# A change to a kernel

A Trainium2 kernel in Tile. Each change is traced through the code before it is run; then its result is given, and at the end why.

## The inputs

From the reference program:

~~~python
D_MODEL = 2048
BATCH = 1
SEQ = 512
DEPTH = 2
CHUNK = 64
N_MIXERS = 2
Q_BLOCK = 128
MLA_HEADS = 16
QK_NOPE = 128
QK_ROPE = 64
V_HEAD = 128
Q_LORA = 512
KV_LORA = 512
ROPE_THETA = 10000.0
MLA_QK = QK_NOPE + QK_ROPE
MLA_WIDTH = MLA_HEADS * V_HEAD
MLA_IN = Q_LORA + KV_LORA + QK_ROPE + MLA_WIDTH
ML_HEADS = 8
ML_QK = 128
ML_V = 256
ML_QK_WIDTH = ML_HEADS * ML_QK
ML_WIDTH = ML_HEADS * ML_V
CONV_W = 4
ML_IN = 2 * ML_QK_WIDTH + 2 * ML_WIDTH + 2 * ML_HEADS + ML_WIDTH
ALPHA = (2 * DEPTH) ** 0.25
BETA = (8 * DEPTH) ** -0.25
EPS = 1e-6
kernel_name = 'hybrid_mla_mlstm_deepnorm'
_drawn_inputs = setup_inputs
def setup_inputs(seed: int = 0) -> dict:
    key = jax.random.key(seed)
    ks = jax.random.split(key, 20)
    n_a = (DEPTH + N_MIXERS - 1) // N_MIXERS
    n_b = DEPTH // N_MIXERS
    def nrm(k, shape, scale):
        return jax.random.normal(k, shape, jnp.float32) * scale
    x = nrm(ks[0], (BATCH, SEQ, D_MODEL), 1.0)
    offsets = jax.random.randint(ks[1], (BATCH, 1), 0, 4096, dtype=jnp.int32)
    positions = offsets + jnp.arange(SEQ, dtype=jnp.int32)[None, :]
    mla_w_in = nrm(ks[2], (n_a, D_MODEL, MLA_IN), D_MODEL ** -0.5)
    mla_q_norm = 1.0 + nrm(ks[3], (n_a, Q_LORA), 0.02)
    mla_w_qb = nrm(ks[4], (n_a, Q_LORA, MLA_HEADS * MLA_QK), Q_LORA ** -0.5)
    mla_kv_norm = 1.0 + nrm(ks[5], (n_a, KV_LORA), 0.02)
    mla_w_kvb = nrm(ks[6], (n_a, KV_LORA, MLA_HEADS * (QK_NOPE + V_HEAD)), KV_LORA ** -0.5)
    mla_w_out = nrm(ks[7], (n_a, MLA_WIDTH, D_MODEL), BETA * MLA_WIDTH ** -0.5)
    ml_w_in = nrm(ks[8], (n_b, D_MODEL, ML_IN), D_MODEL ** -0.5)
    ml_conv_w = nrm(ks[9], (n_b, CONV_W, 2 * ML_QK_WIDTH), CONV_W ** -0.5)
    ml_conv_b = nrm(ks[10], (n_b, 2 * ML_QK_WIDTH), 0.02)
    i_bias = nrm(ks[11], (n_b, ML_HEADS), 0.1)
    f_bias = jnp.linspace(3.0, 6.0, ML_HEADS, dtype=jnp.float32)[None, :] + nrm(ks[12], (n_b, ML_HEADS), 0.1)
    ml_gate_b = jnp.concatenate([i_bias, f_bias], axis=-1)
    ml_head_norm = 1.0 + nrm(ks[13], (n_b, ML_WIDTH), 0.02)
    ml_w_out = nrm(ks[14], (n_b, ML_WIDTH, D_MODEL), BETA * ML_WIDTH ** -0.5)
    ln_w = 1.0 + nrm(ks[15], (DEPTH, D_MODEL), 0.02)
    ln_b = nrm(ks[16], (DEPTH, D_MODEL), 0.02)
    return {'x': x, 'positions': positions,
            'mla_w_in': mla_w_in, 'mla_q_norm': mla_q_norm, 'mla_w_qb': mla_w_qb,
            'mla_kv_norm': mla_kv_norm, 'mla_w_kvb': mla_w_kvb, 'mla_w_out': mla_w_out,
            'ml_w_in': ml_w_in, 'ml_conv_w': ml_conv_w, 'ml_conv_b': ml_conv_b,
            'ml_gate_b': ml_gate_b, 'ml_head_norm': ml_head_norm, 'ml_w_out': ml_w_out,
            'ln_w': ln_w, 'ln_b': ln_b}
def setup_inputs(seed=0):
    import zlib
    import numpy as np
    out = dict(_drawn_inputs(seed))
    spreads = {}
    factors = {'mla_q_norm': 8.0, 'mla_kv_norm': 8.0, 'ml_conv_b': 8.0, 'ml_head_norm': 8.0}
    for name, (base, spread) in spreads.items():
        noise = np.random.default_rng([zlib.crc32(name.encode()), seed]).standard_normal(out[name].shape)
        drawn = base * np.exp(spread * noise) if base else spread * noise
        out[name] = __import__('jax').numpy.asarray(drawn.astype(out[name].dtype))
    for name, factor in factors.items():
        out[name] = (out[name] * factor).astype(out[name].dtype)
    return out
~~~

## The kernel

This version passes the check below.

~~~python
import math
from contextlib import ExitStack
import concourse.bass as bass
import concourse.tile as tile
from concourse import mybir
from concourse._compat import with_exitstack
from concourse.masks import make_identity
F32 = mybir.dt.float32
F32R = mybir.dt.float32r
I32 = mybir.dt.int32
AF = mybir.ActivationFunctionType
ALU = mybir.AluOpType
AX = mybir.AxisListType
P = 128
D_MODEL = 2048
SEQ = 512
KT = D_MODEL // P
NTB = SEQ // P
EPS = 1e-6
ALPHA = 4.0 ** 0.25
H0 = 16
NOPE = 128
ROPE = 64
LORA = 512
QK = NOPE + ROPE
Z0 = 2 * LORA + ROPE
H1 = 8
DK = 128
DV = 256
O_K = H1 * DK
O_V = 2 * H1 * DK
O_O = O_V + H1 * DV
O_G = O_O + H1 * DV
O_Z = O_G + 2 * H1
N_H, N_V, N_T, N_E, N_E2 = 56, 12, 14, 3, 3
N_RAW, N_HL = 2, 3
MAGIC = 12582912.0
TWO_PI = 2.0 * math.pi
def _pieces(value, bits):
    out = []
    for b in bits:
        e = math.floor(math.log2(value)) - b + 1
        p = math.floor(value / 2.0 ** e) * 2.0 ** e
        out.append(p)
        value -= p
    return out + [value]
class Task:
    def __init__(self, gen, ready):
        self.gen, self.ready, self.done = gen, ready, False
class Ahead:
    def __init__(self, makers, ahead):
        self.makers, self.ahead, self.items = makers, ahead, []
    def __len__(self):
        return len(self.makers)
    def __getitem__(self, i):
        while len(self.items) < min(i + 1 + self.ahead, len(self.makers)):
            self.items.append(self.makers[len(self.items)]())
        return self.items[i]
class Kern:
    def __init__(self, ctx, tc):
        self.tc, self.nc = tc, tc.nc
        pool = lambda name, **kw: ctx.enter_context(tc.tile_pool(name=name, bufs=1, **kw))
        self.const = pool("const")
        self.wp = pool("wp")
        self.sb = pool("sb")
        self.psp = pool("psp", space=bass.MemoryType.PSUM)
        self.dram = pool("dram", space=bass.MemoryType.DRAM)
        self.n = 0
        self.clk = 0.0
        self.width = 2
        self.queue, self.active = [], []
    def add(self, gen, delay=0.0):
        t = Task(gen, self.clk + delay)
        self.queue.append(t)
        return t
    def _run(self, t):
        try:
            t.ready = next(t.gen) + self.clk
        except StopIteration:
            t.done = True
            self.active.remove(t)
    def tick(self):
        while True:
            while self.queue and len(self.active) < self.width and self.queue[0].ready <= self.clk:
                self.active.append(self.queue.pop(0))
            due = [t for t in self.active if t.ready <= self.clk]
            if not due:
                return
            self._run(min(due, key=lambda t: t.ready))
    def finish(self, t):
        while not t.done:
            if t not in self.active and len(self.active) < self.width:
                self.active.append(self.queue.pop(0))
                continue
            self._run(t if t in self.active else self.active[0])
    def name(self, s):
        self.n += 1
        return f"{s}{self.n}"
    def h(self, dt=F32):
        return self.sb.tile([P, SEQ], dt, tag="h", bufs=N_H, name=self.name("h"))
    def v(self, dt=F32):
        return self.sb.tile([P, 516], dt, tag="v", bufs=N_V, name=self.name("v"))
    def t(self, dt=F32):
        return self.sb.tile([P, SEQ], dt, tag="t", bufs=N_T, name=self.name("t"))
    def e(self, dt=F32):
        return self.sb.tile([P, SEQ], dt, tag="e", bufs=N_E, name=self.name("e"))
    def e2(self):
        return self.sb.tile([P, 256], F32, tag="e2", bufs=N_E2, name=self.name("e2"))
    def acc(self):
        return self.psp.tile([P, SEQ], F32, tag="acc", bufs=4, name=self.name("acc"))
    def ps(self):
        return self.psp.tile([P, SEQ], F32, tag="ps", bufs=4, name=self.name("ps"))
    def small(self, w=1, bufs=8):
        return self.const.tile([P, w], F32, tag=f"s{w}", bufs=bufs, name=self.name("s"))
    def split(self, src, hi, lo):
        self.nc.scalar.copy(hi, src)
        self.nc.vector.tensor_tensor(lo, src, hi.bitcast(F32), op=ALU.subtract)
    def weights(self, src):
        shape = list(src.shape)
        n = math.prod(shape[1:])
        raw = self.wp.tile([P, 1024], F32, tag="raw", bufs=N_RAW, name=self.name("raw"))
        hi = self.wp.tile([P, 1024], F32R, tag="whi", bufs=N_HL, name=self.name("whi"))
        lo = self.wp.tile([P, 1024], F32R, tag="wlo", bufs=N_HL, name=self.name("wlo"))
        if len(shape) == 3:
            view = lambda a: a[:, :n].rearrange("p (k c) -> p k c", k=shape[1])
            self.nc.sync.dma_start(view(raw), src)
        else:
            view = lambda a: a[:, :n].rearrange("p (k h c) -> p k h c", k=shape[1], h=shape[2])
            r = view(raw)
            for k in range(shape[1]):
                self.nc.sync.dma_start(r[:, k], src[:, k])
        self.split(raw[:, :n], hi[:, :n], lo[:, :n])
        return view(hi), view(lo)
    def mm(self, out, lhsT, rhs, start, stop):
        self.nc.tensor.matmul(out, lhsT, rhs, start=start, stop=stop)
        self.clk += math.prod(rhs.shape[1:]) / 2400.0
    def mm3(self, out, a, b, start, stop):
        self.mm(out, a[0], b[0], start, False)
        self.mm(out, a[0], b[1], False, False)
        self.mm(out, a[1], b[0], False, stop)
    def gemm_b(self, w, row0, col0, x, ncol=2, kts=4):
        nk = len(x)
        out = [self.acc() for _ in range(ncol)]
        for k0 in range(0, nk, kts):
            src = w[row0 + k0 * P : row0 + (k0 + kts) * P, col0 : col0 + ncol * P]
            wh, wl = self.weights(src.rearrange("(k p) c -> p k c", p=P))
            for j in range(ncol):
                js = slice(j * P, (j + 1) * P)
                for k in range(kts):
                    kk = k0 + k
                    self.mm3(out[j], (wh[:, k, js], wl[:, k, js]), x[kk], kk == 0, kk == nk - 1)
                    if k % 2:
                        self.tick()
        return out
    def gemm_a(self, w, col0, x, toks, last=1):
        nk = len(x)
        out = {tb: self.acc() for tb in toks}
        units = []
        for k0 in range(0, nk, 2):
            src = w[k0 * P : (k0 + 2) * P, col0 : col0 + 512]
            wh, wl = self.weights(src.rearrange("(k p) c -> p k c", p=P))
            units += [(k0 + k, x[k0 + k], (wh[:, k], wl[:, k])) for k in range(2)]
            if nk - 2 * last <= k0 < nk - 2:
                continue
            for i, tb in enumerate(toks):
                s = slice(tb * P, (tb + 1) * P)
                for kk, (xh, xl), wk in units:
                    self.mm3(out[tb], (xh[:, s], xl[:, s]), wk, kk == 0, kk == nk - 1)
                self.tick()
            units = []
        return out
    def rsqrt_small(self, a, w=1):
        nc = self.nc
        y = self.small(w)
        nc.gpsimd.tensor_tensor(y, a, self.mhalf[:, :w], op=ALU.pow)
        return self.newton(y, a, self.small(w), nc.vector)
    def newton(self, y, a, t, eng):
        eng.tensor_tensor(t, y, y, op=ALU.mult)
        eng.tensor_tensor(t, t, a, op=ALU.mult)
        eng.tensor_scalar(t, t, -0.5, 1.5, ALU.mult, ALU.add)
        eng.tensor_tensor(y, y, t, op=ALU.mult)
        return y
    def constants(self):
        nc = self.nc
        c = self.const
        self.ident = c.tile([P, P], F32, name="ident")
        make_identity(nc, self.ident)
        self.ones = c.tile([P, P], F32, name="ones")
        nc.gpsimd.memset(self.ones, 1.0)
        self.mhalf = c.tile([P, 4], F32, name="mhalf")
        nc.gpsimd.memset(self.mhalf, -0.5)
        self.half_pi = c.tile([P, 1], F32, name="half_pi")
        nc.gpsimd.memset(self.half_pi, math.pi / 2)
        warm = c.tile([P, 1], F32, name="warm")
        nc.scalar.copy(warm, self.half_pi)
    def params(self, rope_c, q_norm, kv_norm, conv_w, conv_b, head_norm, gate_b, ln_w, ln_b):
        nc = self.nc
        c = self.const
        self.rope_c = c.tile([P, 2], F32, name="rope_c")
        nc.gpsimd.dma_start(self.rope_c, rope_c)
        rows = self.e()
        loads = [(conv_w[0].rearrange("j (c p) -> (j c) p", p=P), 64), (conv_b[0].rearrange("(c p) -> c p", p=P), 16),
                 (head_norm[0].rearrange("(c p) -> c p", p=P), 16), (ln_w[0].rearrange("(c p) -> c p", p=P), 16),
                 (ln_b[0].rearrange("(c p) -> c p", p=P), 16)]
        r0 = 0
        for src, n in loads:
            nc.gpsimd.dma_start(rows[r0 : r0 + n, 0:P], src)
            r0 += n
        nc.gpsimd.dma_start(rows[0:4, P : 2 * P], q_norm[0].rearrange("(c p) -> c p", p=P))
        nc.gpsimd.dma_start(rows[4:8, P : 2 * P], kv_norm[0].rearrange("(c p) -> c p", p=P))
        tp = self.ps()
        nc.tensor.transpose(tp[:, 0:P], rows[:, 0:P], self.ident)
        nc.tensor.transpose(tp[:, P : P + 8], rows[0:8, P : 2 * P], self.ident[0:8, 0:8])
        par = c.tile([P, P + 8], F32, name="par")
        nc.vector.tensor_copy(par, tp[:, : P + 8])
        self.conv_w = lambda j, ct: par[:, j * 16 + ct : j * 16 + ct + 1]
        self.conv_b = lambda ct: par[:, 64 + ct : 65 + ct]
        self.head_norm = lambda vt: par[:, 80 + vt : 81 + vt]
        self.lnw0 = lambda kt: par[:, 96 + kt : 97 + kt]
        self.lnb0 = lambda kt: par[:, 112 + kt : 113 + kt]
        self.q_norm = lambda j: par[:, 128 + j : 129 + j]
        self.kv_norm = lambda j: par[:, 132 + j : 133 + j]
        self.gate_b = c.tile([P, 1], F32, name="gate_b")
        nc.gpsimd.dma_start(self.gate_b[64:72, :], gate_b[0, 0:H1].rearrange("(h o) -> h o", o=1))
        nc.gpsimd.dma_start(self.gate_b[96:104, :], gate_b[0, H1 : 2 * H1].rearrange("(h o) -> h o", o=1))
    def rope_tables(self, positions):
        nc, V = self.nc, self.nc.vector
        pi = self.e(I32)
        nc.gpsimd.dma_start(pi, positions[0:1, :].broadcast_to([P, SEQ]))
        x, q, cos, sin = self.e(), self.e(), self.v()[:, :SEQ], self.v()[:, :SEQ]
        V.tensor_copy(x, pi)
        V.tensor_scalar(x, x, self.rope_c[:, 0:1], None, ALU.mult)
        big = _pieces(TWO_PI * 4096.0, (12, 12))
        two = _pieces(TWO_PI, (12, 12))
        q1 = self.e()
        def rounded(out, scale):
            V.tensor_scalar(out, x, scale, MAGIC, ALU.mult, ALU.add)
            V.tensor_scalar(out, out, MAGIC, None, ALU.subtract)
        def less(k, c):
            V.scalar_tensor_tensor(x, k, -c, x, op0=ALU.mult, op1=ALU.add)
        rounded(q1, 1.0 / (TWO_PI * 4096.0))
        less(q1, big[0])
        less(q1, big[1])
        rounded(q, 1.0 / TWO_PI)
        for c in two:
            less(q, c)
        less(q1, big[2])
        V.tensor_scalar(x, x, 3.1415925, -3.1415925, ALU.min, ALU.max)
        nc.scalar.activation(sin, x, AF.Sin, scale=self.rope_c[:, 1:2])
        V.scalar_tensor_tensor(q, x, -1.0, x, op0=ALU.mult, op1=ALU.max)
        nc.scalar.activation(cos, q, AF.Sin, bias=self.half_pi[:, 0:1], scale=-1.0)
        self.cos, self.sin = cos, sin
    def rope(self, src, n):
        nc = self.nc
        a, b, s = self.e(), self.e(), self.e()
        nc.vector.tensor_tensor(b[:n], src, self.sin[:n], op=ALU.mult)
        for r in range(0, n, 32):
            nc.gpsimd.dma_start(s[r ^ 32 : (r ^ 32) + 32], b[r : r + 32])
        nc.vector.tensor_tensor(a[:n], src, self.cos[:n], op=ALU.mult)
        nc.vector.tensor_tensor(a[:n], a[:n], s[:n], op=ALU.add)
        return a
    def load_x(self, x):
        nc = self.nc
        def get(kt):
            st = self.t()
            s3 = st.rearrange("p (b c) -> p b c", c=P)
            nc.scalar.dma_start(s3, x[0, :, kt * P : (kt + 1) * P].rearrange("(b p) c -> p b c", p=P))
            tp = self.ps()
            for tb in range(NTB):
                nc.tensor.transpose(tp[:, tb * P : (tb + 1) * P], s3[:, tb], self.ident)
            hi, lo = self.h(F32R), self.h(F32R)
            self.split(tp, hi, lo)
            return hi, lo
        return get
    def rmsnorm_t(self, psums, w, alloc, out):
        nc = self.nc
        c = [self.t() for _ in range(4)]
        for j in range(4):
            nc.scalar.copy(c[j], psums[j])
        s = None
        for j in range(4):
            sq = self.e()
            nc.scalar.activation(sq, c[j], AF.Square)
            if s is not None:
                nc.vector.tensor_tensor(sq, sq, s, op=ALU.add)
            s = sq
        yield 6.0
        tot = self.ps()
        self.mm(tot, self.ones, s, True, True)
        a, y = self.e(), self.e()
        nc.vector.tensor_scalar(a, tot, 1.0 / LORA, EPS, ALU.mult, ALU.add)
        nc.scalar.sqrt(y, a)
        nc.vector.reciprocal(y, y)
        self.newton(y, a, self.e(), nc.vector)
        for j in range(4):
            nc.vector.scalar_tensor_tensor(c[j], c[j], w(j), y, op0=ALU.mult, op1=ALU.mult)
            hi, lo = alloc(), alloc()
            self.split(c[j], hi, lo)
            out.append((hi, lo))
    def silu_t(self, ps, out):
        nc = self.nc
        y = self.e()
        nc.scalar.activation(y, ps, AF.Exp, scale=-1.0)
        nc.vector.tensor_scalar(y, y, 1.0, None, ALU.add)
        nc.vector.reciprocal(y, y)
        nc.vector.tensor_tensor(out, ps, y, op=ALU.mult)
    def mla(self, x, positions, w_in, w_qb, w_kvb, load_params):
        nc = self.nc
        get = self.load_x(x)
        xT = []
        def lora(col0, first):
            ps = [self.acc() for _ in range(4)]
            for k0 in range(0, KT, 2):
                src = w_in[k0 * P : (k0 + 2) * P, col0 : col0 + LORA]
                wh, wl = self.weights(src.rearrange("(k p) c -> p k c", p=P))
                if first:
                    xT.append(get(k0))
                    xT.append(get(k0 + 1))
                steps = [(j, k) for j in range(4) for k in range(2)]
                if first and k0 < KT - 2:
                    steps.sort(key=lambda a: a[1])
                for j, k in steps:
                    js = slice(j * P, (j + 1) * P)
                    self.mm3(ps[j], (wh[:, k, js], wl[:, k, js]), xT[k0 + k], k0 + k == 0, k0 + k == KT - 1)
                self.tick()
            return ps
        ckv, cq = [], []
        c_ps = lora(LORA, True)
        load_params()
        norms = [self.add(self.rmsnorm_t(c_ps, self.kv_norm, lambda: self.v(F32R)[:, :SEQ], ckv))]
        c_ps = lora(0, False)
        norms.append(self.add(self.rmsnorm_t(c_ps, self.q_norm, lambda: self.h(F32R), cq)))
        self.rope_tables(positions)
        raw = self.wp.tile([P, 1024], F32, tag="raw", bufs=N_RAW, name="kr_raw")
        nc.sync.dma_start(raw.rearrange("p (k c) -> p k c", c=ROPE),
                          w_in[:, 2 * LORA : Z0].rearrange("(k p) c -> p k c", p=P))
        kr_ps = self.acc()
        r3 = raw.rearrange("p (k c) -> p k c", c=ROPE)
        for half in range(2):
            wt = self.wp.tile([P, 1024], F32R, tag="whi", bufs=N_HL, name=f"kr_w{half}")
            w3 = wt.rearrange("p (k c) -> p k c", c=P)
            src = r3[:, half * 8 : half * 8 + 8]
            self.split(src, w3[:, :, 0:ROPE], w3[:, :, ROPE:P])
            for k in range(8):
                kk = half * 8 + k
                self.mm(kr_ps, w3[:, k], xT[kk][0], kk == 0, False)
                self.mm(kr_ps, w3[:, k], xT[kk][1], False, kk == KT - 1)
        kr = self.e()
        nc.scalar.copy(kr[0:ROPE], kr_ps[ROPE:P])
        nc.vector.tensor_tensor(kr[0:ROPE], kr_ps[0:ROPE], kr[0:ROPE], op=ALU.add)
        krot = self.rope(kr[0:ROPE], ROPE)
        krh, krl = self.v(F32R)[:, :SEQ], self.v(F32R)[:, :SEQ]
        nc.scalar.copy(krh[0:ROPE], krot[0:ROPE])
        nc.scalar.copy(krh[ROPE:P], krot[0:ROPE])
        nc.vector.tensor_tensor(krl[0:ROPE], krot[0:ROPE], krh[0:ROPE].bitcast(F32), op=ALU.subtract)
        nc.vector.tensor_tensor(krl[ROPE:P], krot[0:ROPE], krh[0:ROPE].bitcast(F32), op=ALU.subtract)
        g = []
        for p in range(KT // 2):
            for ps in self.gemm_b(w_in, 0, Z0 + 256 * p, xT):
                sz = self.h()
                self.silu_t(ps, sz)
                g.append(sz)
        for t in norms:
            self.finish(t)
        qv = w_qb.rearrange("(k p) (h c) -> p k h c", p=P, c=QK)
        kv = w_kvb.rearrange("(k p) (h c) -> p k h c", p=P, c=2 * NOPE)
        for grp in range(H0 // 4):
            hs = slice(4 * grp, 4 * grp + 4)
            v_ps = [self.acc() for _ in range(NTB)]
            for k0 in range(0, 4, 2):
                wh, wl = self.weights(kv[:, k0 : k0 + 2, hs, NOPE:])
                for k in range(2):
                    ch, cl = ckv[k0 + k]
                    w2 = (wh[:, k].rearrange("p h c -> p (h c)"), wl[:, k].rearrange("p h c -> p (h c)"))
                    for tb in range(NTB):
                        s = slice(tb * P, (tb + 1) * P)
                        self.mm3(v_ps[tb], (ch[:, s], cl[:, s]), w2, k0 + k == 0, k0 + k == 3)
                        if tb % 2:
                            self.tick()
            vt = []
            for tb in range(NTB):
                hi, lo = self.h(F32R), self.h(F32R)
                self.split(v_ps[tb], hi, lo)
                vt.append((hi, lo))
            for pair in range(2):
                ps2 = slice(4 * grp + 2 * pair, 4 * grp + 2 * pair + 2)
                def project(view, c):
                    out = [self.acc() for _ in range(2)]
                    wh, wl = self.weights(view)
                    for j in range(2):
                        for k in range(4):
                            self.mm3(out[j], (wh[:, k, j], wl[:, k, j]), c[k], k == 0, k == 3)
                            if k % 2:
                                self.tick()
                    res = []
                    for j in range(2):
                        hi, lo = self.h(F32R), self.h(F32R)
                        self.split(out[j], hi, lo)
                        res.append((hi, lo))
                    return res
                kt = project(kv[:, :, ps2, 0:NOPE], ckv)
                qt = project(qv[:, :, ps2, 0:NOPE], cq)
                wh, wl = self.weights(qv[:, :, ps2, NOPE:QK])
                wh, wl = (w.rearrange("p k h c -> p k (h c)") for w in (wh, wl))
                r_ps = self.acc()
                for k in range(4):
                    self.mm3(r_ps, (wh[:, k], wl[:, k]), cq[k], k == 0, k == 3)
                self.tick()
                rot = self.rope(r_ps, P)
                qr = [self.h(F32R), self.h(F32R)]
                for j in range(2):
                    a, b = slice(64 * j, 64 * j + 64), slice(64 - 64 * j, 128 - 64 * j)
                    nc.scalar.copy(qr[j][a], rot[a])
                    nc.vector.tensor_tensor(qr[j][b], rot[a], qr[j][a].bitcast(F32), op=ALU.subtract)
                for j in range(2):
                    hh = 2 * pair + j
                    vs = [(hi[:, hh * P : (hh + 1) * P], lo[:, hh * P : (hh + 1) * P]) for hi, lo in vt]
                    i = 4 * grp + hh
                    g[i] = g[i], self.add(self.attend(qt[j], kt[j], qr[j], (krh, krl), vs, g[i]), 6.0)
        return g
    def attend(self, q, k, qr, kr, vs, g):
        nc = self.nc
        scale = QK ** -0.5
        big, mid, low = self.t(), self.t(), self.t()
        pt = [mid[:, 384:512], low[:, 0:256], mid[:, 0:384], big]
        for bi in range(NTB):
            n = (bi + 1) * P
            qs = slice(bi * P, (bi + 1) * P)
            s = self.ps()
            self.mm3(s[:, :n], (q[0][:, qs], q[1][:, qs]), (k[0][:, :n], k[1][:, :n]), True, False)
            self.mm(s[:, :n], qr[:, qs], kr[0][:, :n], False, False)
            self.mm(s[:, :n], qr[:, qs], kr[1][:, :n], False, True)
            nc.vector.memset(s[0:64, n - 64 : n], -3.0e38)
            m, b, tot, r = (self.small() for _ in range(4))
            nc.vector.tensor_reduce(m, s[:, :n], AX.X, ALU.max, negate=True)
            nc.vector.tensor_scalar(b, m, scale, None, ALU.mult)
            nc.scalar.activation(pt[bi], s[:, :n], AF.Exp, bias=b, scale=scale, accum_out=tot)
            nc.vector.reciprocal(r, tot)
            nc.vector.tensor_scalar(pt[bi], pt[bi], r, None, ALU.mult)
            yield 1.0 if bi < 3 else 4.5
        hi = [self.t(F32R) for _ in range(3)]
        lo = [self.t(F32R) for _ in range(3)]
        part = lambda a: [a[0], a[1][:, 0:384], a[2][:, 0:256], a[1][:, 384:512]]
        hi, lo = part(hi), part(lo)
        for kb in range(NTB):
            tp = self.ps()
            n = (NTB - kb) * P
            for bi in range(kb, NTB):
                nc.tensor.transpose(tp[:, (bi - kb) * P : (bi - kb + 1) * P], pt[bi][:, kb * P : (kb + 1) * P], self.ident)
                self.clk += 0.107
            self.split(tp[:, :n], hi[kb], lo[kb])
            yield 0.5 if kb < 3 else 3.0
        o = self.ps()
        for kb in range(NTB):
            self.mm3(o[:, kb * P :], vs[kb], (hi[kb], lo[kb]), kb == 0, kb == NTB - 1)
        nc.vector.tensor_tensor(g, o, g, op=ALU.mult)
    def out_proj(self, w_out, g, resid, finish):
        nc = self.nc
        r, tasks = {}, []
        stats = {tb: self.const.tile([P, 4, 6], F32, tag="bn", bufs=4, name=self.name("bn")) for tb in range(NTB)}
        blocks = [((0, 1, 2, 3), 0), ((0, 1, 2, 3), 1)] + [(p, c) for p in ((0, 1), (2, 3)) for c in (2, 3)]
        for toks, cb in blocks:
            for tb in toks:
                t = r[tb, cb] = self.t()
                resid(tb, cb, t)
            out = self.gemm_a(w_out, cb * 512, g, toks, 3 if toks[0] == 2 and cb == 3 else 1)
            for tb in toks:
                t = r[tb, cb]
                nc.vector.scalar_tensor_tensor(t, t, ALPHA, out[tb], op0=ALU.mult, op1=ALU.add)
                nc.vector.bn_stats(stats[tb][:, cb], t)
            if cb == 3:
                moments = {}
                for tb in toks:
                    mv, a = self.small(2, 4), self.small()
                    nc.vector.bn_aggr(mv, stats[tb])
                    nc.vector.tensor_scalar(a, mv[:, 1:2], EPS, None, ALU.add)
                    moments[tb] = mv[:, 0:1], self.rsqrt_small(a)
                tasks.append(self.add(finish(toks, r, moments)))
        return tasks
    def gates(self, w_in, x):
        nc = self.nc
        raw = self.wp.tile([P, 1024], F32, tag="raw", bufs=N_RAW, name="g_raw")
        r3 = raw[:, : KT * 16].rearrange("p (k c) -> p k c", c=16)
        nc.sync.dma_start(r3, w_in[:, O_G:O_Z].rearrange("(k p) c -> p k c", p=P))
        ps = self.acc()
        for half in range(2):
            wt = self.wp.tile([P, 1024], F32R, tag="whi", bufs=N_HL, name=f"g_w{half}")
            nc.gpsimd.memset(wt.bitcast(F32), 0.0)
            w4 = wt.rearrange("p (k a b c) -> p k a b c", a=2, b=2, c=32)
            src = r3[:, half * 8 : half * 8 + 8].rearrange("p k (b c) -> p k b c", c=H1)
            self.split(src, w4[:, :, 0, :, 0:H1], w4[:, :, 1, :, 0:H1])
            w3 = wt.rearrange("p (k c) -> p k c", c=P)
            for k in range(8):
                kk = half * 8 + k
                self.mm(ps, w3[:, k], x[kk][0], kk == 0, False)
                self.mm(ps, w3[:, k], x[kk][1], False, kk == KT - 1)
        return self.gate_rows(ps)
    def gate_rows(self, ps):
        nc, V = self.nc, self.nc.vector
        tmp, gi, lf = self.e(), self.h(), self.h()
        nc.scalar.activation(tmp[0:8], ps[64:72], AF.Identity, bias=self.gate_b[64:72])
        V.tensor_tensor(gi[0:8], ps[0:8], tmp[0:8], op=ALU.add)
        nc.scalar.activation(tmp[32:40], ps[96:104], AF.Identity, bias=self.gate_b[96:104])
        f = self.e()
        V.tensor_tensor(f[0:8], ps[32:40], tmp[32:40], op=ALU.add)
        a, s = self.e(), self.e()
        f, a, s, lf8, gi8 = f[0:8], a[0:8], s[0:8], lf[0:8], gi[0:8]
        V.scalar_tensor_tensor(a, f, -1.0, f, op0=ALU.mult, op1=ALU.min)
        nc.scalar.activation(a, a, AF.Exp)
        V.tensor_scalar(s, a, 2.0, None, ALU.add)
        V.reciprocal(s, s)
        V.tensor_tensor(s, s, a, op=ALU.mult)
        V.tensor_tensor(a, s, s, op=ALU.mult)
        V.tensor_scalar(lf8, a, 1.0 / 17, None, ALU.mult)
        for d in range(15, 1, -2):
            V.scalar_tensor_tensor(lf8, lf8, 1.0 / d, a, op0=ALU.add, op1=ALU.mult)
        V.scalar_tensor_tensor(s, lf8, 1.0, s, op0=ALU.add, op1=ALU.mult)
        V.tensor_scalar(f, f, 0.0, None, ALU.min)
        V.scalar_tensor_tensor(lf8, s, -2.0, f, op0=ALU.mult, op1=ALU.add)
        m, cum, one = self.h(), self.e(), self.e()
        m8, cum, one = m[0:8], cum[0:8], one[0:8]
        nc.gpsimd.memset(one, 1.0)
        V.tensor_tensor_scan(m8, lf8, gi8, 0.0, op0=ALU.add, op1=ALU.max)
        rows = self.h()
        nc.gpsimd.memset(rows[0:64], 0.0)
        nc.scalar.activation(rows[32:40], m8, AF.Exp, scale=-1.0)
        R = [self.h(F32R) for _ in range(3)]
        for a in R:
            nc.gpsimd.memset(a.bitcast(F32), 0.0)
        R = [R[0], R[1][:, 0:384], R[2][:, 0:256], R[1][:, 384:512]]
        for sb in range(NTB):
            n = SEQ - sb * P
            ts = slice(sb * P, SEQ)
            V.tensor_tensor_scan(cum[:, :n], one[:, :n], lf8[:, ts], 0.0, op0=ALU.mult, op1=ALU.add)
            V.tensor_tensor(rows[0:8, sb * P : (sb + 1) * P], gi8[:, sb * P : (sb + 1) * P], cum[:, 0:P], op=ALU.subtract)
            V.tensor_tensor(cum[:, :n], cum[:, :n], m8[:, ts], op=ALU.subtract)
            nc.scalar.copy(R[sb][0:8], cum[:, :n])
            V.tensor_tensor(R[sb][32:40], cum[:, :n], R[sb][0:8].bitcast(F32), op=ALU.subtract)
        self.R = R
        yield 30.0
        tp = self.ps()
        for sb in range(NTB):
            nc.tensor.transpose(tp[:, sb * 64 : (sb + 1) * 64], rows[0:64, sb * P : (sb + 1) * P], self.ident[0:64, 0:64])
        gt = self.h()
        V.tensor_copy(gt[:, 0:256], tp[:, 0:256])
        self.gt = gt[:, 0:256].rearrange("p (s c) -> p s c", c=64)
        sel = self.const.tile([P, 8], F32R, name="sel")
        nc.gpsimd.memset(sel.bitcast(F32), 0.0)
        nc.scalar.copy(sel[0:8], self.ident[0:8, 0:8])
        nc.scalar.copy(sel[32:40], self.ident[32:40, 32:40])
        self.sel = sel
    def conv_silu(self, ps, ct):
        nc, V = self.nc, self.nc.vector
        a, y = self.e(), self.e()
        V.tensor_scalar(a, ps, self.conv_w(3, ct), self.conv_b(ct), ALU.mult, ALU.add)
        for d in range(1, 4):
            V.scalar_tensor_tensor(a[:, d:], ps[:, : SEQ - d], self.conv_w(3 - d, ct), a[:, d:], op0=ALU.mult, op1=ALU.add)
        nc.scalar.activation(y, a, AF.Exp, scale=-1.0)
        V.tensor_scalar(y, y, 1.0, None, ALU.add)
        V.reciprocal(y, y)
        nc.gpsimd.tensor_tensor(a, a, y, op=ALU.mult)
        hi, lo = self.h(F32R), self.h(F32R)
        self.split(a, hi, lo)
        return hi, lo
    def gate_out(self, w_in, x, hd):
        nc, V = self.nc, self.nc.vector
        out = []
        o_ps = self.gemm_b(w_in, 0, O_O + hd * DV, x)
        eo = []
        for ps in o_ps:
            y = self.h()
            nc.scalar.activation(y, ps, AF.Exp, scale=-1.0)
            V.tensor_scalar(y, y, 1.0, None, ALU.add)
            eo.append(y)
        z_ps = self.gemm_b(w_in, 0, O_Z + hd * DV, x)
        for y, ps in zip(eo, z_ps):
            t = self.e()
            nc.scalar.activation(t, ps, AF.Exp, scale=-1.0)
            V.scalar_tensor_tensor(y, t, 1.0, y, op0=ALU.add, op1=ALU.mult)
            V.reciprocal(y, y)
            V.tensor_tensor(y, ps, y, op=ALU.mult)
            out.append(y)
        return out
    def cell(self, hd, q, k, vs, gate, gscr):
        nc, V = self.nc, self.nc.vector
        part = lambda a: [a[0], a[1][:, 0:384], a[2][:, 0:256], a[1][:, 384:512]]
        d = part([self.t() for _ in range(3)])
        hi = part([self.t(F32R) for _ in range(3)])
        lo = part([self.t(F32R) for _ in range(3)])
        sel = self.sel[0:64, hd : hd + 1].broadcast_to([64, P])
        for sb in range(NTB):
            n = SEQ - sb * P
            rb = self.ps()
            self.mm(rb[:, :n], sel, self.R[sb][0:64], True, True)
            nc.scalar.activation(d[sb], rb[:, :n], AF.Exp, bias=self.gt[:, sb, hd : hd + 1])
            nc.gpsimd.affine_select(out=d[sb][:, 0:P], in_=d[sb][:, 0:P], compare_op=ALU.is_ge, fill=0.0,
                                    base=0, pattern=[[1, P]], channel_multiplier=-1)
            s = self.ps()
            ss = slice(sb * P, (sb + 1) * P)
            self.mm3(s[:, :n], (k[0][:, ss], k[1][:, ss]), (q[0][:, sb * P :], q[1][:, sb * P :]), True, True)
            V.scalar_tensor_tensor(d[sb], s[:, :n], DK ** -0.5, d[sb], op0=ALU.mult, op1=ALU.mult)
            self.split(d[sb], hi[sb], lo[sb])
            yield 1.5 if sb < 3 else 3.0
        c0 = (hd % 2) * 258
        hn = {}
        def values(tb):
            hp = self.ps()
            for sb in range(tb + 1):
                blk = slice((tb - sb) * P, (tb - sb + 1) * P)
                sh, sl = hi[sb][:, blk], lo[sb][:, blk]
                vh, vl = vs[sb]
                self.mm(hp[:, 0:258], sh, vh[:, c0 : c0 + 258], sb == 0, False)
                self.mm(hp[:, 0:258], sl, vh[:, c0 : c0 + 258], False, False)
                self.mm(hp[:, 0:256], sh, vl[:, c0 : c0 + 256], False, sb == tb)
            rd, ss, a = self.small(), self.small(), self.small()
            V.tensor_copy(a, hp[:, 256:257])
            V.scalar_tensor_tensor(a, a, -1.0, a, op0=ALU.mult, op1=ALU.max)
            V.tensor_tensor(a, a, self.gt[:, tb, 32 + hd : 33 + hd], op=ALU.max)
            V.reciprocal(rd, a)
            t = hn[tb] = self.e2()
            nc.scalar.activation(t, hp[:, 0:DV], AF.Square, scale=rd, accum_out=ss)
            V.tensor_scalar(ss, ss, 1.0 / DV, EPS, ALU.mult, ALU.add)
            y = self.rsqrt_small(ss)
            V.tensor_tensor(y, y, rd, op=ALU.mult)
            V.tensor_scalar(t, hp[:, 0:DV], y, None, ALU.mult)
        def turn(tb):
            tp = self.ps()
            for j in range(2):
                nc.tensor.transpose(tp[:, j * P : (j + 1) * P], hn[tb][:, j * P : (j + 1) * P], self.ident)
                self.clk += 0.107
            ts = slice(tb * P, (tb + 1) * P)
            for j in range(2):
                V.scalar_tensor_tensor(gate[j][:, ts], tp[:, j * P : (j + 1) * P], self.head_norm(2 * hd + j),
                                       gate[j][:, ts], op0=ALU.mult, op1=ALU.mult)
        for tb in range(NTB):
            values(tb)
            yield 2.5
            if tb:
                turn(tb - 1)
        yield 3.0
        turn(NTB - 1)
        if gscr is not None:
            for i in range(2):
                nc.sync.dma_start(gscr[(2 * hd + i) * P : (2 * hd + i + 1) * P], gate[i])
    def v_block(self, w_in, x, pair, toks):
        out = self.gemm_a(w_in, O_V + pair * 512, x, toks)
        res = {}
        for tb in toks:
            hi, lo = self.v(F32R), self.v(F32R)
            self.nc.gpsimd.memset(hi.bitcast(F32), 1.0)
            view = lambda a: a.rearrange("p (h c) -> p h c", c=258)[:, :, 0:DV]
            self.split(out[tb].rearrange("p (h c) -> p h c", c=DV), view(hi), view(lo))
            res[tb] = (hi, lo)
        return res
    def mlstm(self, w_in, x, gscr, before):
        tasks = []
        for pair in range(H1 // 2):
            if pair == 0:
                vs = self.v_block(w_in, x, 0, (0, 1))
                self.finish(before)
                vs.update(self.v_block(w_in, x, 0, (2, 3)))
                rows = self.add(self.gates(w_in, x))
            else:
                vs = self.v_block(w_in, x, pair, (0, 1, 2, 3))
            gate = self.gate_out(w_in, x, 2 * pair)
            q_ps = self.gemm_b(w_in, 0, pair * 256, x)
            q = [self.conv_silu(q_ps[j], 2 * pair + j) for j in range(2)]
            k_ps = self.gemm_b(w_in, 0, O_K + pair * 256, x)
            k = [self.conv_silu(k_ps[j], 8 + 2 * pair + j) for j in range(2)]
            if pair == 0:
                self.finish(rows)
            for j in range(2):
                hd = 2 * pair + j
                if j:
                    gate = self.gate_out(w_in, x, hd)
                t = self.add(self.cell(hd, q[j], k[j], vs, gate, gscr if pair < 3 else None))
                tasks.append((t, gate))
        return tasks
@with_exitstack
def hybrid_trunk_kernel(ctx: ExitStack, tc: tile.TileContext, x, positions, mla_w_in, mla_q_norm, mla_w_qb, mla_kv_norm,
                        mla_w_kvb, mla_w_out, ml_w_in, ml_conv_w, ml_conv_b, ml_gate_b, ml_head_norm, ml_w_out,
                        ln_w, ln_b, rope_c, out):
    K = Kern(ctx, tc)
    nc = tc.nc
    K.constants()
    params = lambda: K.params(rope_c, mla_q_norm, mla_kv_norm, ml_conv_w, ml_conv_b, ml_head_norm, ml_gate_b, ln_w, ln_b)
    n1 = K.dram.tile([SEQ, D_MODEL], F32, name="n1")
    gscr = K.dram.tile([D_MODEL, SEQ], F32, name="gscr")
    rows = lambda a, tb, cb: a[tb * P : (tb + 1) * P, cb * 512 : (cb + 1) * 512]
    g = K.mla(x, positions, mla_w_in[0], mla_w_qb[0], mla_w_kvb[0], params)
    x1 = []
    def resid0(tb, cb, t):
        nc.scalar.dma_start(t, rows(x[0], tb, cb))
    def finish0(toks, r, moments):
        for tb in toks:
            for cb in range(4):
                t = r[tb, cb]
                nc.vector.tensor_scalar(t, t, moments[tb][0], moments[tb][1], ALU.subtract, ALU.mult)
                nc.gpsimd.dma_start(rows(n1, tb, cb), t)
        yield 5.0
        t0 = toks[0] * P
        for kt in range(KT):
            if toks[0] == 0:
                x1.append((K.h(F32R), K.h(F32R)))
            tp = K.ps()
            for i, tb in enumerate(toks):
                nc.tensor.transpose(tp[:, i * P : (i + 1) * P], r[tb, kt // 4][:, (kt % 4) * P : (kt % 4 + 1) * P], K.ident)
                K.clk += 0.107
            y = K.e2()
            nc.vector.tensor_scalar(y, tp[:, :256], K.lnw0(kt), K.lnb0(kt), ALU.mult, ALU.add)
            K.split(y, x1[kt][0][:, t0 : t0 + 256], x1[kt][1][:, t0 : t0 + 256])
            yield 0.8
    def g0(i):
        def f():
            t, task = g[i]
            K.finish(task)
            hi, lo = K.h(F32R), K.h(F32R)
            K.split(t, hi, lo)
            return hi, lo
        return f
    first, second = K.out_proj(mla_w_out[0], Ahead([g0(i) for i in range(H0)], 2), resid0, finish0)
    K.finish(first)
    cells = K.mlstm(ml_w_in[0], x1, gscr, second)
    def bcast(src, cb):
        t = K.h()
        nc.scalar.dma_start(t, src[0:1, cb * 512 : (cb + 1) * 512].broadcast_to([P, 512]))
        return t
    def g1(i):
        def f():
            task, gate = cells[i // 2]
            K.finish(task)
            hi, lo = K.h(F32R), K.h(F32R)
            t = gate[i % 2]
            if i < 12:
                t = K.wp.tile([P, 1024], F32, tag="raw", bufs=N_RAW, name=K.name("g_raw"))[:, :SEQ]
                nc.sync.dma_start(t, gscr[i * P : (i + 1) * P])
            K.split(t, hi, lo)
            return hi, lo
        return f
    ln0 = {}
    def resid1(tb, cb, t):
        nc.scalar.dma_start(t, rows(n1, tb, cb))
        if cb not in ln0:
            ln0[cb] = bcast(ln_w[0:1], cb), bcast(ln_b[0:1], cb)
        w, b = ln0[cb]
        nc.gpsimd.tensor_tensor(t, t, w, op=ALU.mult)
        nc.gpsimd.tensor_tensor(t, t, b, op=ALU.add)
    ln1 = {}
    def finish1(toks, r, moments):
        for tb in toks:
            for cb in range(4):
                if cb not in ln1:
                    ln1[cb] = bcast(ln_w[1:2], cb), bcast(ln_b[1:2], cb)
                w, b = ln1[cb]
                t = r[tb, cb]
                nc.vector.scalar_tensor_tensor(t, t, moments[tb][0], w, op0=ALU.subtract, op1=ALU.mult)
                nc.vector.scalar_tensor_tensor(t, t, moments[tb][1], b, op0=ALU.mult, op1=ALU.add)
                nc.sync.dma_start(rows(out[0], tb, cb), t)
                yield 2.0
    for t in K.out_proj(ml_w_out[0], Ahead([g1(i) for i in range(KT)], 2), resid1, finish1):
        K.finish(t)
_INS = ["x", "positions", "mla_w_in", "mla_q_norm", "mla_w_qb", "mla_kv_norm", "mla_w_kvb", "mla_w_out", "ml_w_in",
        "ml_conv_w", "ml_conv_b", "ml_gate_b", "ml_head_norm", "ml_w_out", "ln_w", "ln_b"]
def _rope_constants():
    import numpy as np
    p = np.arange(P)
    freq = 10000.0 ** (-2.0 * (p % 32) / ROPE)
    return np.stack([freq, np.where(p % 64 < 32, 1.0, -1.0)], axis=1).astype(np.float32)
def kernel(**inputs):
    import numpy as _np
    import concourse.bacc as _bacc
    from concourse.bass_utils import run_bass_kernel_spmd as _run
    nc = _bacc.Bacc("TRN2", target_bir_lowering=False, num_devices=1)
    arrays, args = {}, []
    given = [(name, _np.ascontiguousarray(inputs[name])) for name in _INS] + [("rope_c", _rope_constants())]
    for name, a in given:
        arrays[f"in_{name}_dram"] = a
        args.append(nc.dram_tensor(f"in_{name}_dram", a.shape, mybir.dt.from_np(a.dtype), kind="ExternalInput").ap())
    args.append(nc.dram_tensor("out_0_dram", (1, SEQ, D_MODEL), F32, kind="ExternalOutput").ap())
    with tile.TileContext(nc) as tc:
        hybrid_trunk_kernel(tc, *args)
    r = _run(nc, [arrays], core_ids=[0])
    return r.results[0]["out_0_dram"]
~~~

## The check

Each version is built for the chip and then run in the instruction-level simulator with its race detector on. The run must end, and the outputs must be finite and agree with the reference within bounds. A version can fail by a data race, a semaphore race, a deadlock, NaN or inf, wrong values, a read of memory that it has not written, or a refusal by the build. The simulator fills memory that was never written with NaN and refuses most reads of bytes that still belong to an earlier tile. Tile gives a tile its slot at its first write; tiles of one tag take their slots in the order in which the code first writes them, while other ready work may be reordered; a deadlock over slots is found when the kernel is built.

## Change 1, to the kernel above

~~~diff
--- before.py
+++ after.py
@@ -34,6 +34,8 @@
 O_Z = O_G + 2 * H1
 N_H, N_V, N_T, N_E, N_E2 = 56, 12, 14, 3, 3
 N_RAW, N_HL = 2, 3
+N_V = 10
+N_RAW = 3
 MAGIC = 12582912.0
 TWO_PI = 2.0 * math.pi
 def _pieces(value, bits):
~~~

### Trace

1. The single hunk adds two lines after the tuple assignments. `N_V = 10` overrides 12, so tag "v" in pool `sb`, with tiles [128, 516] F32 or F32R, loses two slots. `N_RAW = 3` overrides 2, so tag "raw" in pool `wp`, with tiles [128, 1024] F32, gains one. No instruction, PSUM bank, shape or index changes.

2. Space. A "raw" slot is 1024 * 4 = 4096 bytes per partition. A "v" slot is 516 * 4 = 2064 bytes, padded to 2080, and two of them are 4160. The sum changes by 4096 - 4160 = -64 bytes, so the need does not grow and space closes without a full total.

3. Uses of "raw": `weights`, `kr_raw`, the gates' `g_raw`, and `g1`'s staging tile. Each is first written by a DMA and read by `split` or by the copy and subtract. `bufs=N_RAW` is read when the method runs, after the override, so all callers agree on 3. A third slot only lets a load start earlier. In `g1`, the load of `gscr` rows follows `K.finish(task)`, so the store is written in the code before the load, and Tile tracks that DRAM tile. Nothing here depends on exactly two slots.

4. Uses of "v" in the first layer, in code order. The `kv_norm` task has `alloc` as `lambda: self.v(F32R)[:, :SEQ]`, called twice for each of j = 0..3: 8 tiles, kept in `ckv`. `rope_tables` takes `self.v()[:, :SEQ]` twice, for `cos` and `sin`: 10 tiles. Then `krh, krl = self.v(F32R)[:, :SEQ], self.v(F32R)[:, :SEQ]`: 12 tiles.

5. When does the norm task run? It is added before `lora(0, False)`. Each trip there has 24 matmuls at 512/2400 = 0.213, so the clock gains about 5.1 before each tick. The first tick runs the squares and yields 6.0; two trips later the rest runs and makes the 4 splits. `ckv` is therefore written in the code before `rope_tables`. First-write order is ckv 1..8, then sin and cos as 9 and 10, then krh 11 and krl 12. With 10 slots, the first write of krh, `nc.scalar.copy(krh[0:ROPE], krot[0:ROPE])`, needs one of the first ten released.

6. Can any of the ten be released before krh is needed? The `ckv` tiles are read by `ch, cl = ckv[k0 + k]` in every `grp` and by `project(kv[:, :, ps2, 0:NOPE], ckv)` in every pair; the last read is in grp 3, pair 1. `cos` and `sin` are read by `self.rope(r_ps, P)` in every pair, the last again in grp 3, pair 1. So a slot comes free only after work of grp 3.

7. Could the scheduler pull all those late reads ahead of the attention that needs krh? Tag "h" answers this. After the z gemms, `xT` holds 32 of the 56 slots, `cq` 8 and `g` 16, which is 56. When `xT` dies, 32 are free. Group 0 takes 8 for `vt`, then per pair 4 for kt, 4 for qt and 2 for qr: 8 + 20 = 28. Group 1 needs 8 more for its `vt`, 36 in total. The shortfall must come from group 0's kt, qt, qr or vt, whose last readers are in `attend`.

8. `attend` issues `self.mm(s[:, :n], qr[:, qs], kr[0][:, :n], False, False)` with kr = (krh, krl), already for bi = 0. Even the first head's scores read krh, and its exponentials, transposes and value product follow from them. No head of group 0 finishes without krh, so its vt tiles stay held. Its kt and qr tiles stay held too, since later score blocks read them.

9. The cycle is closed. krh waits for a "v" slot; that slot waits for the grp 3 reads of `ckv` or `cos`/`sin`; grp 3 waits for "h" slots from group 0's attention; that attention waits for krh. Reordering ready work does not help, because tiles of one tag take slots in first-write order.

10. Second layer, briefly. `v_block` takes 8 "v" tiles per pair of heads. Ten slots leave only two for the next pair, so its blocks wait on the previous cells. Whether that alone would stall is secondary, as the first layer already cannot proceed.

11. Weighing: the extra raw slot is harmless and space shrinks. Twelve "v" tiles must live together through the attention, against ten slots, on every schedule. No wrong value or race comes before this. The forecast is a slot deadlock, expected while the kernel is built.

Verdict before the run: it deadlocks (chance of passing: 3 in 100).

### Result

The version deadlocked.

~~~text
DeadlockException: Deadlock detected!
Tile v154_892 (needed by I-894, InstTensorCopy from kernel.py::355) is waiting for a slot of tag 'v' of pool 'sb' (bufs=10); all of that tag's slots are held by v120_648, v121_649, v122_653, v123_654, v124_658, v125_659, v126_663, v127_664, v146_821, v147_822.
Tile e175_974 (needed by I-975, InstTensorTensor from kernel.py::180) is waiting for a slot of tag 'e' of pool 'sb' (bufs=3); all of that tag's slots are held by e151_884, e173_969, e174_970.
Tile acc212_1217 (needed by I-1225, InstMatmult from kernel.py::137) is waiting for a slot of tag 'acc' of pool 'psp' (bufs=4); all of that tag's slots are held by acc156_898, acc157_899, acc194_1083, acc195_1084.
Tile whi224_1310 (needed by I-1313, InstTensorCopy from kernel.py::118) is waiting for a slot of tag 'whi' of pool 'wp' (bufs=3); all of that tag's slots are held by whi215_1220, whi218_1250, whi221_1280.
Tile raw238_1413 (needed by I-1416, InstDMACopy from kernel.py::128) is waiting for a slot of tag 'raw' of pool 'wp' (bufs=3); all of that tag's slots are held by raw223_1309, raw232_1353, raw235_1383.
If the tiles on a line above must be live at the same time, raise bufs= for their tag or give some of them another tag.
  line 782, in kernel: with tile.TileContext(nc) as tc:
~~~

## Trying a fix

Steps 4 to 9 found this fault: v154_892 is krh, and the ten holders, v120_648 to v147_822, are `ckv`, `cos` and `sin`, so `N_V = 10` sets it off. A repair that keeps `N_V = 10` must leave ten "v" tiles; moving `cos` and `sin` to tag "t" adds no slot or byte.

~~~diff
--- before.py
+++ after.py
@@ -230,5 +230,5 @@
         pi = self.e(I32)
         nc.gpsimd.dma_start(pi, positions[0:1, :].broadcast_to([P, SEQ]))
-        x, q, cos, sin = self.e(), self.e(), self.v()[:, :SEQ], self.v()[:, :SEQ]
+        x, q, cos, sin = self.e(), self.e(), self.t(), self.t()
         V.tensor_copy(x, pi)
         V.tensor_scalar(x, x, self.rope_c[:, 0:1], None, ALU.mult)
~~~

Eight `ckv` tiles plus krh and krl are exactly ten. The new risk is tag "t": `cos` and `sin` leave 12 of 14 slots, while two `attend` tasks need about six each once their transposes free score tiles. The two slots return after the last `rope`, before heads 14 and 15 compete with four residual tiles. Second-layer `v_block` tiles may wait for earlier cells, which need no "v", "h" or "acc" slot from the waiting work. Space is unchanged. Chance of passing: 82 in 100.

The patched version passed the check.

The run confirms that ten "v" slots suffice in both layers once `cos` and `sin` leave the tag, and that tag "t" carries them with 14 slots; it was not run on a chip. The patch cures the fault and keeps both lines of the change. It gives up two "t" slots while the tables live, so fewer are left for overlapping `attend` tasks.

## Why change 1 failed

The deciding rule comes from the check's text and the message: a tile takes a slot at its first write, in code order within its tag, and waits while all are held. The first kernel was protected by its twelve "v" slots. By the running number in the tile names, e151 is `krot`, held until `krh` and `krl` are written, and e173 and e174 are `a` and `y` of the query norm, so `newton`'s e175 finds no slot. The norm then never writes `cq`, and the late reads that would free a "v" slot never come.

On a chip. The build stops while the instructions are being ordered, so no program exists and nothing reaches a chip.

The trace in hindsight. The forecast was right. Steps 4 to 6 decided it: twelve tiles, ten slots, `krh` eleventh.

Step 7 is false in "After the z gemms, `xT` holds 32 of the 56 slots". The last two `g` tiles wait for a finished accumulator of the last gemm, and by then at least the first twelve `xT` pairs have had their last read, so the peak is at most 32 + 8 + 14 = 54. Its later count, 28 then 36 against 32 free, stands.

Steps 7 to 9 describe a cycle through "h" that holds on paper, but the message names no "h" tile: the stall comes earlier, through tag "e", which the trace missed. Step 10 leaves a doubt about the second layer with ten slots; the patched version has ten there and passes, so they do not stall it.

To carry over. When a change lowers `bufs` of a shared tag, list its tiles in first-write order with their last reads, and check whether the first tile beyond the count must be written before any holder's last read can run; look at short tags such as "e" for a tile held by the blocked write.
